# A change to a kernel

A Trainium2 kernel in raw Bass. Each change is traced through the code before it is run; then its result is given, and at the end why.

## The inputs

From the reference program:

~~~python
D_MODEL = 1024
BATCH = 1
SEQ = 128
DEPTH = 2
DEC_BATCH = 1
DEC_SEQ = 512
PAST_LEN = 128
GRID_W = 64
HY_W = D_MODEL // 2
HY_BANDS = 16
HY_FEAT = 1 + 2 * HY_BANDS
HY_HIDDEN = 64
SHORT_CONV = 3
SSM_W = D_MODEL // 2
SSM_HEAD_DIM = 64
SSM_HEADS = SSM_W // SSM_HEAD_DIM
SSM_GROUPS = 2
SSM_STATE = 64
SSM_CHUNK = 128
XBC_W = SSM_W + 2 * SSM_GROUPS * SSM_STATE
N_HEADS = 8
KV_HEADS = 2
HEAD_DIM = 64
Q_PER_KV = N_HEADS // KV_HEADS
ATT_W = N_HEADS * HEAD_DIM
KV_W = KV_HEADS * HEAD_DIM
WINDOW = 128
ATT_BLOCK = 128
BAND = ATT_BLOCK + 2 * WINDOW
ROPE_BASE = 10000.0
N_BRANCH = 3
FFN_HIDDEN = ((8 * D_MODEL + 3 * 256 - 1) // (3 * 256)) * 256
SPLIT_SIZES = (3 * HY_W, SSM_W, XBC_W, 2 * SSM_HEADS, ATT_W, KV_W, KV_W, N_BRANCH * D_MODEL)
SPLIT_IDX = tuple(int(s) for s in np.cumsum(SPLIT_SIZES)[:-1])
N_IN = sum(SPLIT_SIZES)
EPS = 1e-6
kernel_name = 'hybrid_dit_prefix_hyena_ssd_swa_step'
F32 = jnp.float32
~~~

The reference program's inputs, by name, type and shape:

~~~text
x_prompt: float32 [1, 128, 1024]
x_sample: float32 [1, 512, 1024]
c: float32 [1, 1024]
cache_k: float32 [1, 2, 128, 2, 64]
cache_v: float32 [1, 2, 128, 2, 64]
state_ssm: float32 [1, 2, 2, 8, 64, 64]
c_ctx: float32 [1024]
ada_w: float32 [2, 1024, 6144]
ada_b: float32 [2, 6144]
norm_mix_pre: float32 [2, 1024]
norm_mix_post: float32 [2, 1024]
norm_ffn_pre: float32 [2, 1024]
norm_ffn_post: float32 [2, 1024]
w_in: float32 [2, 1024, 6672]
hy_conv_w: float32 [2, 3, 1536]
hy_conv_b: float32 [2, 1536]
hy_w1: float32 [2, 33, 64]
hy_b1: float32 [2, 64]
hy_freq1: float32 [2, 64]
hy_w2: float32 [2, 64, 64]
hy_b2: float32 [2, 64]
hy_freq2: float32 [2, 64]
hy_w3: float32 [2, 64, 2048]
hy_decay: float32 [2, 2048]
hy_bias: float32 [2, 2, 512]
ssm_conv_w: float32 [2, 3, 768]
ssm_conv_b: float32 [2, 768]
ssm_a_log: float32 [2, 2, 8]
ssm_dt_bias: float32 [2, 2, 8]
ssm_d: float32 [2, 2, 8]
ssm_norm: float32 [2, 512]
attn_sink: float32 [2, 8]
hy_proj: float32 [2, 512, 1024]
ssm_proj: float32 [2, 512, 1024]
attn_proj: float32 [2, 512, 1024]
w_out: float32 [2, 1024, 1024]
ffn_w_gate: float32 [2, 1024, 2816]
ffn_w_up: float32 [2, 1024, 2816]
ffn_w_down: float32 [2, 2816, 1024]
~~~

## The kernel

This version passes the check below. Parts that the changes do not touch are left out, as marked.

~~~python
from contextlib import ExitStack
import numpy as np
import concourse.bass as bass
from concourse import mybir
ALU = mybir.AluOpType
ACT = mybir.ActivationFunctionType
F32 = mybir.dt.float32
F32R = mybir.dt.float32r
P = 128
D = 1024
DEPTH = 2
LP, LS = 128, 512
T = LP + LS
# ... lines 14 to 16 left out
HY_W = 512
BANDS = 16
FEAT = 1 + 2 * BANDS
HID = 64
HEADS, HD = 8, 64
KV = 2
WINDOW = 128
FF = 2816
KF = FF // P
EPS = 1e-6
NEG = -1.0e30
IN_HY, IN_Z, IN_XBC, IN_DT, IN_Q, IN_K, IN_V, IN_G = 0, 1536, 2048, 2816, 2832, 3344, 3472, 3600
N_IN = 6672
QT = 2
WB = KD * QT * P
RAW = 2
PARTS = 2
ADA_FIRST = 4
ADA_EARLY = 8
ADA_SSD, ADA_ATT = 4, 6
RING_SIZE = (RAW + 2 * PARTS) * WB
ADA_WB = 2 * WB
FPARTS = ((0, 6), (6, 6), (12, 6), (18, 4))
LAST = len(FPARTS) - 1
# ... lines 41 to 47 stand in the diff
               ("cos_odd_t", LS), ("sin_even_t", LS), ("sin_odd_t", LS)):
    CONST[_n] = (_at, _w)
    _at += _w
N_CONST = CONST["cos_even"][0]
N_FIRST = CONST["t_le_i"][0]
N_DFT = _at - N_CONST
LH = LS // 2
def latents_by_parity(a):
    return np.concatenate([a[..., 0::2], a[..., 1::2]], -1)
def constant_tables():
    c = np.zeros((P, N_CONST + N_DFT), np.float64)
    def put(name, a):
        at, w = CONST[name]
        c[:a.shape[0], at:at + w] = a.reshape(a.shape[0], -1)
    p, f = np.arange(P)[:, None], np.arange(P)[None]
    put("ident", (p == f) * 1.0)
    put("ones", np.ones((P, P)))
    put("t_le_i", (p <= f) * 1.0)
# ... lines 66 to 71 stand in the diff
            rot[m + 16, m] = -1.0
        else:
            rot[m - 16, m] = 1.0
    put("rotate", rot)
    nq = HD // 4
    inv = 10000.0 ** (-np.arange(nq) / nq)
    tok = np.arange(LS)
    pos = np.stack([tok // GRID_W, tok % GRID_W])
    ang = np.zeros((P, LS))
    for m in range(P):
        ang[m] = pos[(m % HD) // 32] * np.float32(inv[m % 16])
    put("cos", np.cos(ang))
    put("sin", np.sin(ang))
    before = np.where(f >= p, 0.0, NEG)
    after = np.where(f <= p, 0.0, NEG)
    zero = np.zeros((P, P))
    put("mask", np.concatenate([zero, before, zero, after], 1))
    put("mask_first", np.concatenate([zero, zero, after], 1))
    i = np.arange(LP)
    cosine, sine = np.cos(np.pi * np.outer(i, i) / LP), np.sin(np.pi * np.outer(i, i) / LP)
    forward, inverse = sine.copy(), sine.copy()
    forward[:, 0] = (-1.0) ** i
    inverse[0, :] = (-1.0) ** i
    put("dft_c_p", cosine)
    put("dft_s_p", forward)
    put("idft_s_p", inverse)
    u = np.arange(LH)
    lay = lambda a: a.reshape(2, P, LH).transpose(1, 0, 2)
    for parity, name in enumerate(("even", "odd")):
        angle = np.pi * np.outer(2 * u + parity, u) / LS
        cosine, sine = np.cos(angle), np.sin(angle)
        sine[:, 0] = (-1.0) ** u
        put("cos_" + name, lay(cosine))
        put("sin_" + name, lay(sine))
        put("sin_" + name + "_t", lay(sine.T))
    put("cos_odd_t", lay(cosine.T))
    w = np.stack([np.full(P, 1.0 / LP), np.full(P, 1.0 / LS), np.full(P, 1.0 / LS)], 1)
    w[0] *= (0.5, 0.5, 0.0)
    put("spec_w", w)
    t = np.concatenate([np.arange(LP) / LP, latents_by_parity(np.arange(LS) / LS)])
    put("neg_t", -t.reshape(NT, P).T)
    put("eps", np.full((P, 1), EPS))
    put("pick", np.stack([np.arange(P) % 32 == c for c in range(2)], 1) * 1.0)
    return c.astype(np.float32)
def filter_features():
    t = np.concatenate([np.arange(LP) / LP, latents_by_parity(np.arange(LS) / LS)])
    ang = 2.0 * np.pi * t[None] * np.arange(1, BANDS + 1)[:, None]
    return np.concatenate([t[None], np.cos(ang), np.sin(ang)]).astype(np.float32)
ROWS = {}
_at = 0
for _n, _w in (("mix_pre", 8), ("mix_post", 8), ("ffn_pre", 8), ("ffn_post", 8), ("hy_w", 36), ("hy_b", 12),
               ("ssm_w", 18), ("ssm_b", 6), ("ssm_norm", 4)):
    ROWS[_n] = (_at, _w)
    _at += _w
# ... lines 126 to 143 left out
def build(nc, A, O, known):
    tiles = ExitStack()
    with tiles:
        def sb(name, cols, rows=P):
            return tiles.enter_context(nc.sbuf_tensor(name, [rows, cols], F32))
# ... lines 149 to 151 left out
        def K(name, a=0, b=None, rows=P):
            at, w = CONST[name]
            if at >= N_CONST:
                return arena[0:rows, DFT_AT + at - N_CONST + a:DFT_AT + at - N_CONST + (w if b is None else b)]
            return const[0:rows, at + a:at + (w if b is None else b)]
        def tiled(t, base, n, w=T):
            return t[:, base:base + n * w].rearrange("p (n w) -> p n w", n=n)
        def sb_and_parts(name, cols):
            buffer = sb(name, cols)
            return buffer, nc.alloc_sbuf_tensor_at(name + "_parts", [P, cols], F32R, offset=nc.sbuf_base - 4 * cols)
# ... lines 162 to 164 left out
        ring, ring_parts = sb_and_parts("weights", RING_SIZE)
# ... lines 166 to 180 left out
        arena, arena_parts = sb_and_parts("arena", DFT_AT + (KD + 1) * T)
        ps = tiles.enter_context(nc.psum_tensor("ps", [P, 4 * 1024], F32))
        tensor_done, vector_done = sem("tensor_done"), sem("vector_done")
# ... lines 184 to 191 left out
        Tn, Vc, Sc, Gp = (Steps(known.get(e, {})) for e in "TVSG")
        def slot(s):
            return ps[:, 1024 * s:1024 * s + 1024]
        def tokens(s):
            return ps[:, 1024 * s + 512 - T // 2:1024 * s + 512 + T // 2]
# ... lines 197 to 207 left out
def programs(nc, A, O, env):
    K, tiled, xT, hT, ring, pcols, bcols, modTs = (
        env[n] for n in ("K", "tiled", "xT", "hT", "ring", "pcols", "bcols", "modTs"))
    scale_pres, gain_posts, condT, dt_bias, neg_a = (
        env[n] for n in ("scale_pres", "gain_posts", "condT", "dt_bias", "neg_a"))
    dskip2, dskip, sinks, arena, slot, tokens = (env[n] for n in ("dskip2", "dskip", "sinks", "arena", "slot", "tokens"))
    tensor_done, vector_done, scalar_done, pool_done = (env[n] for n in ("tensor_done", "vector_done", "scalar_done", "pool_done"))
# ... lines 215 to 223 left out
    Tn, Vc, Sc, Gp = (env[n] for n in ("Tn", "Vc", "Sc", "Gp"))
# ... lines 225 to 230 left out
    mrow = arena[:, 0:512 * ADA_FIRST]
    squares = [arena[:, 7000 + T * i:7000 + T * (i + 1)] for i in range(3)]
    h_hi = tiled(arena_parts, DFT_AT, KD)
    h_lo = [tiled(arena_parts, 10240, KD), tiled(normed_parts, 0, KD)]
    zg = tiled(arena, 0, 4)
    xbc = tiled(arena, 2560, 6)
    BT, CT = xbc[:, 4, :], xbc[:, 5, :]
    x_tok = arena[:, 6400:6400 + NT * 512].rearrange("p (c n) -> p c n", c=NT)
    B_tok = arena[:, 8960:8960 + T].rearrange("p (c n) -> p c n", c=NT)
    at = 8960 + T
    dts = arena[:, at:at + 80].rearrange("p (c m) -> p c m", c=NT)
    dA = arena[:, at + 80:at + 160].rearrange("p (c m) -> p c m", c=NT)
    w_end = arena[:, at + 160:at + 240].rearrange("p (r c h) -> p r c h", r=2, c=NT)
    chunk_decay = arena[:, at + 240:at + 280].rearrange("p (c r h) -> p c r h", c=NT, r=2)
    at += 280
    H = arena[:, at:at + 2048].rearrange("p (r c n) -> p r c n", r=2, c=4)
    H_end = arena[:, at + 2048:at + 2560].rearrange("p (r n) -> p r n", r=2)
    at += 2560
    SSD_AT = RAW * WB + T + 4096
    xdt = [[arena[:, at:at + 512], arena[:, at + 512:at + 1024]],
           [H_end.rearrange("p r n -> p (r n)"), ring[:, SSD_AT + 2560:SSD_AT + 3072]]]
    xw_at = at + 1024
    xw = [arena[:, at + 1024:at + 1536], arena[:, at + 1536:at + 2048]]
# ... lines 254 to 260 stand in the diff
    C_dec = [arena[:, a:a + 1024].rearrange("p (r n) -> p r n", r=2) for a in (at, xw_at)]
    E_acc = C_dec
    end_rows = arena[0:64, at:at + 1024]
    G_tri = [a.rearrange("p (r g n) -> p r g n", r=2, g=2)
             for a in (arena[:, at + 1024:at + 1536], ring[:, SSD_AT + 2048:SSD_AT + 2560])]
    at += 1536
    xskip = xbc[:, 0:4, :]
    assert at <= 20120
    ssmY = zg
    v_tok = arena[:, 2560:5120].rearrange("p (c n) -> p c n", c=NT)
    x2T = tiled(arena, 2560, 4)
    x1_tok = arena[:, 5120:7680].rearrange("p (c n) -> p c n", c=NT)
    fsum = arena[:, 7680:10240].rearrange("p (c n) -> p c n", c=NT)
    fdif = arena[:, 10240:12800].rearrange("p (c n) -> p c n", c=NT)
    Yr, Ys = fsum, fdif
    Kr = arena[:, 12800:15360].rearrange("p (c n) -> p c n", c=NT)
    Ks = arena[:, 15360:17920].rearrange("p (c n) -> p c n", c=NT)
    FILT_AT = RAW * WB
    hid2 = ring[:, FILT_AT:FILT_AT + T]
    w3 = [ring[:, FILT_AT + T + 1024 * i:FILT_AT + T + 1024 * i + 512] for i in range(2)]
    decay = [ring[:, FILT_AT + T + 1024 * i:FILT_AT + T + 1024 * (i + 1)].rearrange("p (r n) -> p r n", r=2) for i in (2, 3)]
    arg_2 = arena[:, 15360:15360 + T]
    feat = arena[0:FEAT, 16640:16640 + T]
    hid1 = arena[0:HID, 18440:18440 + T]
# ... lines 285 to 318 left out
    m_hi = [arena_parts[:, a + T * i:a + T * (i + 1)] for a in (5120, 0) for i in range(4)]
    mix = tiled(arena, DFT_AT, 8)
    A_WIDTH = [T * nf for _, nf in FPARTS]
    a_hi = [tiled(arena_parts, 0, nf) for _, nf in FPARTS]
    a_lo = [tiled(arena_parts, T * nf, nf) for _, nf in FPARTS]
    ffn_gate = [arena[:, a:a + T] for a in (18944, 19584, 15360, 16000)]
    PARTS_AT = {"z": (5120, 7168), "up0": (12800, 14848), "up1": (2560, 16896)}
    def k_major(a, lo, cols):
        return a[:, lo:lo + cols].rearrange("(k p) n -> p k n", p=P)
    blocks = []
    def block_of(name, kind, k, cols, src):
        blocks.append((name, kind, k, cols, src))
    ADA_LATER = range(ADA_EARLY, 24)
    IN_CHAIN = [j for j in ADA_LATER][:ADA_SSD]
    IN_ATTENTION = [j for j in ADA_LATER][ADA_SSD:ADA_SSD + ADA_ATT]
    IN_GATES = [j for j in ADA_LATER][ADA_SSD + ADA_ATT:]
    ada_order = []
    def layer_blocks(l):
        def w_in_block(name, kind, lo, cols=QT * P):
            block_of((l,) + name, kind, KD, cols, k_major(A["w_in"][l], lo, cols))
        def ada_block(owner, j):
            ada_order.append((owner, j))
            block_of((owner, "ada", j), "whole", KD, QT * P, k_major(A["ada_w"][owner], QT * P * j, QT * P))
        for j in range(2):
# ... lines 343 to 349 stand in the diff
            w_in_block(("hy", j), "whole", IN_HY + QT * P * j)
        for j in range(2):
            block_of((l, "q", j), "q", KD, QT * P, j)
        w_in_block(("kv",), "parts", IN_K)
        for j in IN_ATTENTION:
            ada_block(l, j)
        for b in range(3):
            for oq in range(4):
                w_in_block(("gate", oq, b), "parts", IN_G + D * b + QT * P * oq)
                if b == 2:
                    block_of((l, "proj", oq, b), "att", 4, QT * P, oq)
                else:
                    block_of((l, "proj", oq, b), "parts", 4, QT * P,
                             k_major((A["hy_proj"], A["ssm_proj"])[b][l], QT * P * oq, QT * P))
                if 4 * b + oq < len(IN_GATES):
                    ada_block(l, IN_GATES[4 * b + oq])
        for oq in range(4):
            block_of((l, "out", oq), "parts", KD, QT * P, k_major(A["w_out"][l], QT * P * oq, QT * P))
        for part_at, (f0, nf) in enumerate(FPARTS):
            for j in range(f0 // QT, (f0 + nf) // QT):
                for u in range(2):
                    block_of((l, "up", u, j), "parts", KD, QT * P,
                             k_major(A[("ffn_w_gate", "ffn_w_up")[u]][l], QT * P * j, QT * P))
                if l + 1 < DEPTH and 1 <= j <= ADA_EARLY:
                    ada_block(l + 1, j - 1)
            down = A["ffn_w_down"][l][f0 * P:(f0 + nf) * P, :]
            if part_at < LAST:
                for oq in range(4):
                    block_of((l, "down", part_at, oq), "parts", nf, QT * P, k_major(down, QT * P * oq, QT * P))
            else:
                for oh in range(2):
                    block_of((l, "down", part_at, oh), "parts", nf, 512, k_major(down, 512 * oh, 512))
# ... lines 382 to 384 left out
    split_blocks = [n for n, blk in enumerate(blocks) if blk[1] not in ("whole", "q")]
# ... lines 386 to 400 left out
    def raw_view(n):
        _, _, k, cols, _ = blocks[n]
        base = WB * (n % RAW)
        return ring[:, base:base + k * cols].rearrange("p (k n) -> p k n", k=k)
# ... lines 405 to 409 left out
    def part_view(m, low):
        _, _, k, cols, _ = blocks[split_blocks[m]]
# ... lines 412 to 415 left out
        return home[:, base:base + k * cols].rearrange("p (k n) -> p k n", k=k)
    def split_index(*name):
        return split_of[(Tn.layer,) + name]
    def weights(pe, *key):
        landed(pe, index[key])
        return raw_view(index[key])
# ... lines 422 to 425 left out
    def weight_parts(pe, *name):
        return weight_parts_of(pe, (Tn.layer,) + name)
    def split_hi(sc, m):
# ... lines 429 to 435 left out
        Sc(sc.copy(part_view(m, 0), raw_view(n)).then_inc(scalar_done, 1), "hi", m)
# ... lines 437 to 463 left out
    def used(*name):
        return Tn.known.get(("slot",) + Tn.key(*name), 0)
    HALVES = ((0, T // 2), (T // 2, T))
    def dense(pe, s, w, o, rhs):
        n = len(rhs)
        for k in range(n):
            for lo, hi in HALVES:
                m = pe.matmul(tokens(s)[:, lo:hi], w[:, k, o * P:(o + 1) * P], rhs[k][:, lo:hi], start=k == 0, stop=k == n - 1)
        return m
    def dense_half(pe, dst, w, at, rhs, half, after=None):
        (w_hi, w_lo), (x_hi, x_lo) = w, rhs
        lo, hi = HALVES[half]
# ... lines 476 to 483 left out
    def dense_group(pe, tiles, rhs, half, before, between, *done):
        x_hi, x_lo = rhs
        lo, hi = HALVES[half]
# ... lines 487 to 495 left out
    def dense_parts(pe, s, w, o, rhs, cols=P, after=None):
        (w_hi, w_lo), (x_hi, x_lo) = w, rhs
        n = len(x_hi)
        for k in range(n):
            if after:
                after(k)
            oc = slice(o * cols, (o + 1) * cols)
            for i, (a, x) in enumerate(((w_hi, x_hi), (w_hi, x_lo), (w_lo, x_hi))):
                for lo, hi in HALVES:
                    m = pe.matmul(tokens(s)[0:cols, lo:hi], a[:, k, oc], x[k][:, lo:hi],
                                  start=k == 0 and i == 0, stop=k == n - 1 and i == 2)
        return m
    def tile_list(t, n=KD):
        return [t[:, k, :] for k in range(n)]
    hk = tile_list(hT)
    h1 = (tile_list(h_hi), tile_list(h_lo[0]))
    h2 = (tile_list(h_hi), tile_list(h_lo[1]))
    def channel_sum(pe, name):
        pe.wait_ge(pool_done, Gp["sq", name])
        s = take(pe, "S", "ln", name)
        for lo, hi in HALVES:
            m = pe.matmul(tokens(s)[:, lo:hi], K("ones"), squares[0][:, lo:hi], start=True, stop=True)
        Tn(m.then_inc(tensor_done, 1), "sum", name)
    def rstd_of(sc, name, width):
        sc.wait_ge(tensor_done, Tn["sum", name])
        s = used("ln", name)
        Sc(sc.activation(lnvar, tokens(s), ACT.Ln, scale=1.0 / width, bias=K("eps")).then_inc(scalar_done, 1), "ln", name)
        sc.wait_ge(scalar_done, Sc["ln", name])
        Sc(sc.activation(rstd, lnvar, ACT.Exp, scale=-0.5).then_inc(scalar_done, 1), "rstd", name)
# ... lines 525 to 537 left out
    def one_sum(pe, s, src, half, first, last):
        lo, hi = HALVES[half]
        return pe.matmul(tokens(s)[:, lo:hi], K("ones"), src[:, lo:hi], start=first, stop=last)
# ... lines 541 to 561 left out
    def half_rstd(sc, q, which, half):
        sc.wait_ge(tensor_done, Tn["seam", q, "sum " + which, half])
        lo, hi = HALVES[half]
        src = tokens(used("seam", q, "rstd " + which, half))[:, lo:hi]
        Sc(sc.activation(lnvar[:, lo:hi], src, ACT.Ln, scale=1.0 / D, bias=K("eps"))
# ... lines 567 to 570 left out
    def x_square(sc, q, k, half):
        lo, hi = HALVES[half]
# ... lines 573 to 576 left out
    def modulate(sc, q, k, half):
        l, i = norm_of(q)
        sc.wait_ge(vector_done, Vc["seam", q, "xn", k, half])
        for lo, hi, c in SPANS[half]:
# ... lines 581 to 583 left out
        lo, hi = HALVES[half]
        Sc(sc.copy(h_hi[:, k, lo:hi], hT[:, k, lo:hi]).then_inc(scalar_done, 1), "seam", q, "h_hi", k, half)
    def residual(dve, q, k, half):
        l, i = q // 2, q % 2
        lo, hi = HALVES[half]
# ... lines 589 to 593 left out
        for lo, hi, c in SPANS[half]:
# ... lines 595 to 597 left out
    def normalize(dve, q, half):
        lo, hi = HALVES[half]
# ... lines 600 to 603 left out
    def low(dve, q, k, half):
        lo, hi = HALVES[half]
# ... lines 606 to 610 left out
    def closing_tensor(pe, q, weight, rhs, done_with):
        last = q == 2 * DEPTH - 1
        n = len(rhs[0])
        for o in range(full_tiles(q)):
            w, at = weight(o)
            s = take(pe, "S", "seam", q, "out", o)
            Tn(dense_parts(pe, s, w, at // P, rhs,
# ... lines 618 to 678 left out
    def opening_tensor(pe, q):
# ... lines 680 to 683 left out
        for half in range(2):
# ... lines 685 to 688 left out
            dense_group(pe, tiles, (h1, h2)[i], half,
# ... lines 690 to 703 left out
    with nc.Block() as block:
        @block.tensor
        def _(pe):
            def modulation_rows(s, w, cols):
                for i in range(2):
                    for q in range(4):
                        k = 4 * i + q
                        m = pe.matmul(slot(s)[32 * q:32 * q + 32, 0:cols], condT[:, k, :], w[:, k, :], start=i == 0, stop=i == 1)
                return m
            def ada_rows(pe, owner, j):
                w = weights(pe, owner, "ada", j)
# ... lines 715 to 717 left out
            def ada_columns(pe, owner, j):
# ... lines 719 to 721 left out
                for t in range(QT):
                    m = pe.matmul(slot(s)[:, 2 * t:2 * t + 2], rows[:, t * P:(t + 1) * P], K("pick"),
                                  start=True, stop=True)
                Tn(m.then_inc(tensor_done, 1), "mcol", owner, j)
            def rows_turned(pe, owner):
                pe.wait_ge(rows_in, 160 * (owner + 1))
                s = take(pe, "V", "pcol", owner)
                pe.transpose(slot(s)[:, 0:N_ROWS], prow[0:N_ROWS, :], K("ident", rows=N_ROWS)[:, 0:N_ROWS])
                pe.transpose(slot(s)[:, 512:560], brow[0:48, :], K("ident", 0, 48, 48))
                pe.wait_ge(hidden_in, 128 * (owner + 1))
                Tn(pe.transpose(slot(s)[:, 560:564], hrow, K("ident", 0, 4, 4)).then_inc(tensor_done, 1), "pcol", owner)
# ... lines 733 to 737 left out
            def first_columns(j):
                pe.wait_ge(scalar_done, Sc["mrow", "first", j])
                s = take(pe, "V", "mcol", "first", j)
                for t in range(4):
                    m = pe.matmul(slot(s)[:, 2 * t:2 * t + 2], mrow[:, 512 * j + t * P:512 * j + (t + 1) * P], K("pick"),
# ... lines 743 to 746 left out
            for k in range(KD):
                s = take(pe, "V", "xT", k)
                for n in range(NT):
                    m = pe.transpose(token_tiles(s)[:, n * P:(n + 1) * P], xrows[:, n, k * P:(k + 1) * P], K("ident"))
# ... lines 751 to 753 left out
            Tn(pe.transpose(slot(s)[:, 0:16], crow, K("ident", 0, 16, 16)).then_inc(tensor_done, 1), "cond")
# ... lines 755 to 761 left out
            first_columns(1)
            first_rows(2)
            first_columns(2)
            first_rows(3)
            first_columns(3)
            for l in range(DEPTH):
                at_layer(l)
                def hidden(n, lhs, rhs):
                    s = take(pe, "V", "arg", n)
                    for lo, hi in HALVES:
                        m = pe.matmul(tokens(s)[0:HID * n, lo:hi], lhs, rhs[:, lo:hi], start=True, stop=True)
                    Tn(m.then_inc(tensor_done, 1), "arg", n)
                opening_tensor(pe, 2 * l - 1)
                if l == 0:
                    pe.wait_ge(const_in, 16)
                pe.wait_ge(filt_in, 16 * (6 * l + 4))
                hidden(1, w1sb, feat)
                for o in range(6):
                    if o % QT == 0:
                        w = weight_parts(pe, "xbc", o // QT)
                    s = take(pe, "V", "conv", "xbc", o)
                    Tn(dense_parts(pe, s, w, o % QT, h1).then_inc(tensor_done, 1), "conv", "xbc", o)
                    if o % QT == QT - 1:
                        w_used("xbc", o // QT)
# ... lines 786 to 799 stand in the diff
                for i in range(8):
                    m = pe.transpose(slot(s)[:, 64 * i:64 * i + 64], init_rows[:, 128 * i:128 * (i + 1)], K("ident", 0, 64, 64))
                Tn(m.then_inc(tensor_done, 1), "H0")
                pe.wait_ge(scalar_done, Sc["xbc", 5])
                for c in range(NT):
                    s = take(pe, "V", "x_tok", c)
                    for o in range(5):
                        m = pe.transpose(slot(s)[:, 128 * o:128 * (o + 1)], xbc[:, o, c * P:(c + 1) * P], K("ident"))
                    Tn(m.then_inc(tensor_done, 1), "x_tok", c)
                pe.wait_ge(vector_done, Vc["dA"])
                s = take(pe, "S", "decays")
                for r, tri in enumerate(("t_gt_j", "t_lt_j")):
                    pe.matmul(slot(s)[:, 40 * r:40 * r + 40].rearrange("p (c h) -> p c h", c=NT), K(tri),
                              dA[:, :, 8 * r:8 * r + 8], start=True, stop=True)
                dAg = dA.rearrange("p c (r g h) -> p c r g h", r=2, g=2)
                for g in range(2):
                    for r in range(2):
                        m = pe.matmul(slot(s)[64 * g:64 * g + 64, 512 + 20 * r:532 + 20 * r].rearrange("p (c h) -> p c h", c=NT),
                                      K("ones", 0, 64), dAg[:, :, r, g, :], start=True, stop=True)
                Tn(m.then_inc(tensor_done, 1), "decays")
                def decay_sums(c, r):
                    pe.wait_ge(pool_done, Gp["dA_tri", c, r])
                    s = take(pe, "S", "seg", c, r)
                    for half in range(2):
                        m = pe.matmul(slot(s)[:, 512 * half:512 * half + 512], K(("t_gt_j", "t_lt_j")[r]),
                                      dA_tri[:, r, 512 * half:512 * half + 512], start=True, stop=True)
                    Tn(m.then_inc(tensor_done, 1), "seg", c, r)
                    if c >= 1:
                        s = take(pe, "S", "acc", c, r)
                        for g in range(2):
                            m = pe.matmul(slot(s)[64 * g:64 * g + 64, 0:512], K("ones", 0, 64),
# ... lines 831 to 854 left out
                for r in range(2):
                    for hh in range(4):
                        m = pe.transpose(slot(s)[0:64, 512 * r + 128 * hh:512 * r + 128 * hh + 128],
                                         H_end[:, r, 64 * hh:64 * hh + 64], K("ident"))
# ... lines 859 to 892 left out
                def q_projection(o):
                    w = weights(pe, l, "q", o // QT)
                    s = take(pe, "S", "q", o, reuse=(l, "U", 1, "p") if o == 0 else (l, "U", 1, 0, ("cos", "sin")[o - 1]) if o < 3
                             else (l, "q", 1))
                    Tn(dense(pe, s, w, o % QT, hk).then_inc(tensor_done, 1), "q", o)
# ... lines 898 to 930 left out
                def hy_project(o):
                    w = weights(pe, l, "hy", o // QT)
                    s = take(pe, "V", "conv", "hy", o)
                    Tn(dense(pe, s, w, o % QT, hk).then_inc(tensor_done, 1), "conv", "hy", o)
                    if o % QT == QT - 1:
                        w_used("hy", o // QT)
                def turn(b, o):
# ... lines 938 to 941 left out
                    for c in range(NT):
                        src = raw[:, 0:LP] if c == 0 else by_parity[:, (c - 1) // 2, P * ((c - 1) % 2):P * ((c - 1) % 2) + P]
                        m = pe.transpose(token_tiles(s)[:, c * P:(c + 1) * P], src, K("ident"))
# ... lines 945 to 986 left out
                def turned_pairs(o):
# ... lines 988 to 990 left out
                    Tn(pe.matmul(slot(s)[:, 0:512], K("rotate"), src[:, LP:T], start=True, stop=True)
# ... lines 992 to 1013 left out
                w = weight_parts(pe, "kv")
                for o, name in enumerate((("q", 4), ("vT",))):
                    s = take(pe, "S", *name)
                    Tn(dense_parts(pe, s, w, o, h2, after=None if o else h2_tile("att")).then_inc(tensor_done, 1), *name)
# ... lines 1018 to 1021 left out
                for c in range(NT):
                    m = pe.transpose(token_tiles(s)[:, c * P:(c + 1) * P], vT[:, c * P:(c + 1) * P], K("ident"))
# ... lines 1024 to 1026 left out
                pe.transpose(slot(s)[:, 0:P], kc_rows, K("ident"))
                Tn(pe.transpose(slot(s)[:, 512:640], kT[:, 0:P], K("ident")).then_inc(tensor_done, 1), "kcT")
# ... lines 1029 to 1041 left out
                def turn_probs(n):
# ... lines 1043 to 1045 left out
                    for g in range(2):
                        for j in range(n_keys(b)):
                            m = pe.transpose(slot(s)[:, 512 * g + 128 * j:512 * g + 128 * (j + 1)],
                                             S_sb[n % 3][:, g, 128 * j:128 * (j + 1)], K("ident"))
# ... lines 1050 to 1076 left out
                for b in range(3):
                    for oq in range(4):
                        w = weight_parts(pe, "gate", oq, b)
                        for o in range(QT):
                            s = take(pe, "S", "gate", oq, b, o)
                            Tn(dense_parts(pe, s, w, o, h2).then_inc(tensor_done, 1), "gate", oq, b, o)
                        w_used("gate", oq, b)
                        w = weight_parts(pe, "proj", oq, b)
                        for o in range(QT):
                            s = take(pe, "V", "proj", oq, b, o)
                            Tn(dense_parts(pe, s, w, o, (y_hi[b], tile_list(y_lo[b], 4)),
# ... lines 1088 to 1095 left out
                closing_tensor(pe, 2 * l, lambda o: (weight_parts(pe, "out", o // QT), P * (o % QT)), (m_hi, tile_list(m_lo)),
                               lambda o, half: w_used("out", o // QT) if half and o % QT == QT - 1 else None)
                opening_tensor(pe, 2 * l)
                for i, (f0, nf) in enumerate(FPARTS):
                    for j in range(max(1, f0 // QT), (f0 + nf) // QT):
                        for u, name in enumerate(("fgate", "fup")):
                            w = weight_parts(pe, "up", u, j)
                            for o in range(QT):
                                s = take(pe, "SV"[u], name, QT * j + o)
                                Tn(dense_parts(pe, s, w, o, h2).then_inc(tensor_done, 1), name, QT * j + o)
# ... lines 1106 to 1113 left out
                    if i < LAST:
                        for o in range(KD):
                            if o % QT == 0:
                                w = weight_parts(pe, "down", i, o // QT)
                            s = take(pe, "V" if i else "S", "down", i, o)
                            Tn(dense_parts(pe, s, w, o % QT, a_parts,
# ... lines 1120 to 1123 left out
                closing_tensor(pe, 2 * l + 1, lambda o: (weight_parts(pe, "down", LAST, o // 4), P * (o % 4)), a_parts,
                               lambda o, half: w_used("down", LAST, o // 4) if half and o % 4 == 3 else None)
            for n in range(NT):
                pe.wait_ge(vector_done, Vc["seam", 2 * DEPTH - 1, "x", KD - 1, int(n >= 2)])
                s = take(pe, "SV"[n >= 3], "out row", n)
                for k in range(KD):
                    m = pe.transpose(slot(s)[:, k * P:(k + 1) * P], xT[:, k, n * P:(n + 1) * P], K("ident"))
                Tn(m.then_inc(tensor_done, 1), "out row", n)
        @block.vector
        def _(dve):
# ... lines 1134 to 1169 left out
            for j in range(ADA_FIRST):
                modulation(0, 4 * j, 4, "first", j)
            dve.wait_ge(vector_done, Vc["mcol", "first", ADA_FIRST - 1])
            pre_gain(0, 0)
            for b in range(2):
                split_lo(dve, split_of[0, "z", b])
            for l in range(DEPTH):
                at_layer(l)
                pcol, bcol, modT = pcols[l], bcols[l], modTs[l]
                opening_vector(dve, 2 * l - 1, [split_index("xbc", 0)])
                if l == 0:
                    dve.wait_ge(const_in, 16)
                dve.wait_ge(rowvec_in, 64 * (l + 1))
                for e in range(2):
                    half = slice(64 * e, 64 * e + 64)
                    Vc(dve.tensor_tensor(dskip[half, :], dskip2[half, e:8:2], dskip2[half, 8 + e:16:2], ALU.add)
                       .then_inc(vector_done, 1), "dskip")
                dve.wait_ge(scalar_done, Sc["exp_a"])
                Vc(dve.tensor_scalar(neg_a[:, :], neg_a[:, :], -1.0, None, ALU.mult).then_inc(vector_done, 1), "neg_a")
                def row(name, k, rows=1):
                    return pcol[:, ROWS[name][0] + k:ROWS[name][0] + k + rows]
                def arg(n):
                    dve.wait_ge(tensor_done, Tn["arg", n])
# ... lines 1193 to 1199 stand in the diff
                    pi = float(np.nextafter(np.float32(np.pi), np.float32(0)))
                    dve.wait_ge(vector_done, Vc.count)
                    Vc(dve.tensor_scalar(turns, h, float(np.float32(1 / TWO_PI)), big, ALU.mult, ALU.add).then_inc(vector_done, 1))
                    dve.wait_ge(vector_done, Vc.count)
                    Vc(dve.tensor_scalar(turns, turns, -big, None, ALU.add).then_inc(vector_done, 1))
                    for part_ in (hi, lo):
                        dve.wait_ge(vector_done, Vc.count)
                        Vc(dve.scalar_tensor_tensor(out=h, in0=turns, scalar=-part_, in1=h, op0=ALU.mult, op1=ALU.add)
                           .then_inc(vector_done, 1))
                    dve.wait_ge(vector_done, Vc.count)
                    Vc(dve.tensor_scalar(h, h, pi, -pi, ALU.min, ALU.max).then_inc(vector_done, 1), "arg_in", n)
                arg(1)
                split_lo(dve, split_index("xbc", 1))
                def conv(kind, o, dst, name):
                    dve.wait_ge(tensor_done, Tn["conv", kind, o])
                    src = tokens(used("conv", kind, o))
                    n = {"xbc": 6, "hy": 12}[kind]
                    tag = {"xbc": "ssm", "hy": "hy"}[kind]
                    w = [row(tag + "_w", n * j + o) for j in range(3)]
                    Vc(dve.tensor_scalar(dst, src, w[1], row(tag + "_b", o), ALU.mult, ALU.add).then_inc(vector_done, 1))
                    for lo, hi in ((0, LP), (LP, T)):
                        dve.wait_ge(vector_done, Vc.count)
                        Vc(dve.scalar_tensor_tensor(out=dst[:, lo + 1:hi], in0=src[:, lo:hi - 1], scalar=w[0],
                                                    in1=dst[:, lo + 1:hi], op0=ALU.mult, op1=ALU.add).then_inc(vector_done, 1))
                        dve.wait_ge(vector_done, Vc.count)
                        Vc(dve.scalar_tensor_tensor(out=dst[:, lo:hi - 1], in0=src[:, lo + 1:hi], scalar=w[2],
                                                    in1=dst[:, lo:hi - 1], op0=ALU.mult, op1=ALU.add).then_inc(vector_done, 1))
# ... lines 1227 to 1233 stand in the diff
                        arg(2)
                dve.wait_ge(tensor_done, Tn["dt_tok"])
                raw = slot(used("dt_tok"))[:, 0:80].rearrange("p (c m) -> p c m", c=NT)
                v, e, u = sp_a, sp_b, sp_c
                v3 = v.rearrange("p (c m) -> p c m", c=NT)
                Vc(dve.tensor_tensor(v3, raw, dt_bias[:, :].unsqueeze(1).broadcast_to([P, NT, 16]), ALU.add)
                   .then_inc(vector_done, 1), "dt_tok")
                dve.wait_ge(vector_done, Vc.count)
                Vc(dve.scalar_tensor_tensor(out=e, in0=v, scalar=-1.0, in1=v, op0=ALU.mult, op1=ALU.min)
                   .then_inc(vector_done, 1), "dt_abs")
                dve.wait_ge(scalar_done, Sc["dt_exp"])
                Vc(dve.tensor_scalar(u, e, 1.0, None, ALU.add).then_inc(vector_done, 1), "dt_u")
                dve.wait_ge(vector_done, Vc.count)
                dve.wait_ge(tensor_done, Tn["H0"])
                flat = dts.rearrange("p c m -> p (c m)")
                dAf = dA.rearrange("p c m -> p (c m)")
                Vc(dve.scalar_tensor_tensor(out=e, in0=u, scalar=-1.0, in1=e, op0=ALU.add, op1=ALU.subtract)
                   .then_inc(vector_done, 1))
                Vc(dve.reciprocal(dAf, u).then_inc(vector_done, 1), "u_inverse")
                dve.wait_ge(vector_done, Vc.count)
                Vc(dve.tensor_tensor(e, e, dAf, ALU.mult).then_inc(vector_done, 1))
                dve.wait_ge(vector_done, Vc.count)
                Vc(dve.scalar_tensor_tensor(out=flat, in0=v, scalar=0.0, in1=e, op0=ALU.max, op1=ALU.subtract)
# ... lines 1257 to 1279 left out
                def masked_scores(c):
                    dve.wait_ge(tensor_done, Tn["G", c])
                    s = used("G", c)
                    for r, tri in enumerate(("t_le_i", "t_ge_i")):
# ... lines 1284 to 1515 left out
                for b in range(3):
                    for oq in range(4):
                        split_lo(dve, split_index("gate", oq, b) + 1)
                        split_lo(dve, split_index("proj", oq, b) + 1)
                        for o in range(QT):
# ... lines 1521 to 1533 left out
                            Vc(dve.tensor_tensor(dst, sig[g % 3], tokens(used("proj", oq, b, o)), ALU.mult)
# ... lines 1535 to 1555 left out
                for half, (lo, hi) in enumerate(HALVES):
# ... lines 1557 to 1569 left out
                for i, (f0, nf) in enumerate(FPARTS):
                    for j in range(f0 // QT, (f0 + nf) // QT):
# ... lines 1572 to 1574 left out
                        for f in range(QT * j, QT * (j + 1)):
# ... lines 1576 to 1579 left out
                            Vc(dve.tensor_tensor(act[f % 2], ffn_gate[f % 4], tokens(used("fup", f)), ALU.mult)
# ... lines 1581 to 1592 left out
                    for o in range(KD):
                        if o % QT == 0:
                            split_lo(dve, split_index("down", i, o // QT) + 1)
                        if i:
                            dve.wait_ge(tensor_done, Tn["down", i, o])
                            dve.wait_ge(vector_done, Vc["down", i - 1, o]) if i > 1 else dve.wait_ge(scalar_done, Sc["down", 0, o])
                            Vc(dve.tensor_tensor(mix2[:, o, :], mix2[:, o, :], tokens(used("down", i, o)), ALU.add)
# ... lines 1600 to 1604 left out
                def last_part(o, half):
                    lo, hi = HALVES[half]
# ... lines 1607 to 1629 left out
        def _(sc):
            def ada_rows(sc, owner, j):
# ... lines 1632 to 1635 left out
                Sc(sc.copy(mod_rows[n % 2][:, :], slot(used("mrow", owner, j))[:, 0:QT * P])
                   .then_inc(scalar_done, 1), "mrow", owner, j)
            def first_rows(j):
                sc.wait_ge(tensor_done, Tn["mrow", "first", j])
                Sc(sc.copy(mrow[:, 512 * j:512 * (j + 1)], slot(used("mrow", "first", j))[:, 0:512])
# ... lines 1641 to 1645 left out
                for half in range(2):
                    x_square(sc, -1, k, half)
            first_rows(0)
            first_rows(1)
            for half in range(2):
                half_rstd(sc, -1, "n", half)
            for j in range(2, ADA_FIRST):
                first_rows(j)
            for b in range(2):
                split_hi(sc, split_of[0, "z", b])
            for l in range(DEPTH):
                at_layer(l)
                opening_scalar(sc, 2 * l - 1, [split_index("xbc", 0)])
                if l == 0:
                    sc.wait_ge(const_in, 16)
                sc.wait_ge(rowvec_in, 64 * (l + 1))
                Sc(sc.activation(neg_a[:, :], neg_a[:, :], ACT.Exp).then_inc(scalar_done, 1), "exp_a")
                for half, (lo, hi) in enumerate(HALVES):
                    sc.wait_ge(tensor_done, Tn["seam", 2 * l - 1, "group", half])
                    for o in range(4):
                        which = ("first", "second")[o // 2]
                        src = pair_tile(used("seam", 2 * l - 1, which, half), o % 2)
                        Sc(sc.activation(zg[:, o, lo:hi], src, ACT.Silu).then_inc(scalar_done, 1), "seam", 2 * l - 1, which, half)
                sc.wait_ge(vector_done, Vc["arg_in", 1])
# ... lines 1670 to 1681 stand in the diff
                sc.wait_ge(vector_done, Vc["dt_abs"])
                Sc(sc.activation(sp_b, sp_b, ACT.Exp).then_inc(scalar_done, 1), "dt_exp")
                sc.wait_ge(vector_done, Vc["u_inverse"])
                Sc(sc.activation(sp_c, sp_c, ACT.Ln).then_inc(scalar_done, 1), "dt_ln")
                sc.wait_ge(tensor_done, Tn["decays"])
                s = used("decays")
                Sc(sc.activation(w_end.rearrange("p r c h -> p (r c h)"), slot(s)[:, 0:80], ACT.Exp).then_inc(scalar_done, 1))
                Sc(sc.activation(chunk_decay.rearrange("p c r h -> p r c h"),
                                 slot(s)[:, 512:552].rearrange("p (r c h) -> p r c h", r=2, c=NT), ACT.Exp)
                   .then_inc(scalar_done, 1), "decays")
                for c in range(NT):
                    if c == 1:
                        for j in IN_CHAIN:
                            ada_rows(sc, l, j)
                    for r in range(2):
                        sc.wait_ge(tensor_done, Tn["seg", c, r])
                        if c >= 2:
                            sc.wait_ge(tensor_done, Tn["y", c - 2])
                        Sc(sc.activation(E_seg[c % 2][:, r, :], slot(used("seg", c, r)), ACT.Exp).then_inc(scalar_done, 1), "seg", c, r)
                        if c == 2 and r == 0:
                            sc.wait_ge(state_out, 64 * (l + 1))
                        if c:
                            sc.wait_ge(tensor_done, Tn["acc", c, r])
                            Sc(sc.activation(E_acc[c % 2][:, r, :], slot(used("acc", c, r))[:, 0:512], ACT.Exp)
# ... lines 1706 to 1723 left out
                    sc.wait_ge(tensor_done, Tn["K", i, "p"])
# ... lines 1725 to 1735 left out
                            sc.wait_ge(tensor_done, Tn["K", i, a, kind])
# ... lines 1737 to 1744 left out
                def q_kept(o):
                    sc.wait_ge(tensor_done, Tn["q", o])
                    Sc(sc.copy(qT[o] if o < 4 else kT, tokens(used("q", o))).then_inc(scalar_done, 1), "q", o)
                def odd_sums(i):
                    for a in range(2):
                        for kind, dst in zip(("cos", "sin"), U_odd[a]):
# ... lines 1751 to 1753 left out
                            if a == 0 and kind == "sin":
                                Sc(sc.copy(U_mid, slot(used("U", i, a, kind))[0:1, 0:512]).then_inc(scalar_done, 1))
                            Sc(sc.copy(dst, slot(used("U", i, a, kind))[:, 512:1024]).then_inc(scalar_done, 1), "U_odd", i, a)
                sc.wait_ge(vector_done, Vc["ssmY", 3])
                for b in range(2):
                    for o in range(4):
# ... lines 1760 to 1765 left out
                        Sc(sc.copy(dst, token_tiles(used("turn", b, o)).rearrange("p (c n) -> p c n", c=NT)).then_inc(scalar_done, 1), "turn", b, o)
# ... lines 1767 to 1778 left out
                for k in range(KD):
                    Sc(sc.copy(h_hi[:, k, :], hT[:, k, :]).then_inc(scalar_done, 1), "h_hi", "att", k)
                q_kept(4)
                sc.wait_ge(tensor_done, Tn["vT"])
                Sc(sc.copy(vT, tokens(used("vT"))).then_inc(scalar_done, 1), "vT")
                sc.wait_ge(tensor_done, Tn["v"])
                Sc(sc.copy(v_att.rearrange("p c n -> p (c n)"), token_tiles(used("v"))).then_inc(scalar_done, 1), "v")
                sc.wait_ge(tensor_done, Tn["kcT"])
                s = used("kcT")
                Sc(sc.copy(k_rows, slot(s)[:, 512:640]).then_inc(scalar_done, 1), "k_rows")
                Sc(sc.copy(kcT, slot(s)[:, 0:P]).then_inc(scalar_done, 1), "kcT")
# ... lines 1790 to 1797 left out
                def probs_turned(n):
# ... lines 1799 to 1804 left out
                    Sc(sc.copy(PT_sb[n % 3][:, :, 0:w], src[:, :, 0:w]).then_inc(scalar_done, 1), "PT", n)
# ... lines 1806 to 1815 left out
                def merged_high(oq):
                    for m in range(QT * oq, QT * (oq + 1)):
                        sc.wait_ge(pool_done, Gp["merged", m, 2])
                        Sc(sc.copy(m_hi[m], merged[:, m, :]).then_inc(scalar_done, 1), "m_hi", m)
                def branch_high(b):
# ... lines 1821 to 1826 left out
                    for k in range(4):
                        Sc(sc.copy(y_hi[b][k], (hyY, ssmY, attY)[b][:, k, :]).then_inc(scalar_done, 1), "y_hi", b, k)
                branch_high(0)
                order = [(oq, b, o) for b in range(3) for oq in range(4) for o in range(QT)]
                for g, (oq, b, o) in enumerate(order):
# ... lines 1832 to 1836 left out
                    Sc(sc.activation(sig[g % 3], tokens(used("gate", oq, b, o)), ACT.Sigmoid)
# ... lines 1838 to 1847 left out
                def mixed(o, lo, hi, src, *which):
                    Sc(sc.copy(mix[:, o, lo:hi], src).then_inc(scalar_done, 1))
                    Sc(sc.activation(hT[:, o, lo:hi], src, ACT.Square).then_inc(scalar_done, 1), "seam", 2 * l, "branch sq", o, *which)
                def mixed_half(o, half):
                    sc.wait_ge(tensor_done, Tn["seam", 2 * l, "tile", o, half])
                    mixed(o, *HALVES[half], pair_tile(used("seam", 2 * l, "pair", o // 2, half), o % 2), half)
                    Sc.mark("seam", 2 * l, "pair", o // 2, half)
                for o in range(4):
# ... lines 1856 to 1858 left out
                    mixed(o, 0, T, tokens(used("seam", 2 * l, "out", o)))
# ... lines 1860 to 1873 left out
                for half, (lo, hi) in enumerate(HALVES):
# ... lines 1875 to 1878 left out
                for i, (f0, nf) in enumerate(FPARTS):
                    for j in range(f0 // QT, (f0 + nf) // QT):
                        if j:
                            split_hi(sc, split_index("up", 0, j) + 1)
                            for f in range(QT * j, QT * (j + 1)):
# ... lines 1884 to 1886 left out
                                Sc(sc.activation(ffn_gate[f % 4], tokens(used("fgate", f)), ACT.Silu)
                                   .then_inc(scalar_done, 1), "fgate", f)
                            split_hi(sc, split_index("up", 1, j) + 1)
                        for f in range(QT * j, QT * (j + 1)):
                            sc.wait_ge(vector_done, Vc["fup", f])
                            Sc(sc.copy(a_hi[i][:, f - f0, :], act[f % 2]).then_inc(scalar_done, 1), "a_hi", f)
# ... lines 1893 to 1896 left out
                    for o in range(KD):
                        if o % QT == 0:
                            split_hi(sc, split_index("down", i, o // QT) + 1)
                        if i == 0:
                            sc.wait_ge(tensor_done, Tn["down", i, o])
                            Sc(sc.copy(mix2[:, o, :], tokens(used("down", i, o))).then_inc(scalar_done, 1), "down", i, o)
                q = 2 * l + 1
                def branch_square(o, half):
                    lo, hi = HALVES[half]
# ... lines 1906 to 1925 left out
            for n in range(3):
                sc.wait_ge(tensor_done, Tn["out row", n])
                Sc(sc.copy(yrows[:, n, :], slot(used("out row", n))).then_inc(scalar_done, 1), "out row", n)
        @block.gpsimd
        def _(pool):
            for l in range(DEPTH):
# ... lines 1932 to 1935 left out
                for c in range(NT):
                    for r in range(2):
                        if c >= 1:
                            pool.wait_ge(tensor_done, Tn["acc", c - 1, r] if c > 1 else Tn["seg", 0, r])
                        tri = K(("t_le_i", "t_ge_i")[r]).unsqueeze(1).broadcast_to([P, HEADS, P])
# ... lines 1941 to 1995 left out
                for k in range(4, KD - 1):
                    pool.wait_ge(scalar_done, Sc["seam", 2 * l, "branch sq", k, 0])
                    add_square(2 * l, k, *HALVES[0])
                for k in range(1, KD - 1):
                    pool.wait_ge(scalar_done, Sc["seam", 2 * l + 1, "branch sq", k, 0])
                    add_square(2 * l + 1, k, *HALVES[0])
        @block.sync
        def _(sp):
# ... lines 2004 to 2036 left out
            for l in range(DEPTH):
# ... lines 2038 to 2083 left out
                for n, (key, kind, k, cols, src) in enumerate(blocks):
# ... lines 2085 to 2093 left out
                        sp.wait_ge(tensor_done, Tn["used", n - RAW])
# ... lines 2095 to 2126 left out
def kernel(**inputs):
    import concourse.bacc as bacc
    from concourse.bass_utils import run_bass_kernel_spmd as run
    arrays = {f"in_{n}_dram": np.ascontiguousarray(inputs[n]) for n in INPUTS}
# ... lines 2131 to 2142 left out
~~~

## The check

Each version is built for the chip and then run in the instruction-level simulator with its race detector on. The run must end, and the outputs must be finite and agree with the reference within bounds. A version can fail by a data race, a semaphore race, a deadlock, NaN or inf, wrong values, a read of memory that it has not written, or a refusal by the build. The simulator fills memory that was never written with NaN and refuses most reads of bytes that still belong to an earlier tile.

## Change 1, to the kernel above

~~~diff
--- before.py
+++ after.py
@@ -41,7 +41,7 @@
 TWO_PI = 2.0 * np.pi
 CONST = {}
 _at = 0
-for _n, _w in (("ident", P), ("ones", P), ("eps", 1), ("pick", 2), ("t_le_i", P), ("t_ge_i", P), ("t_gt_j", P), ("t_lt_j", P), ("rotate", P),
+for _n, _w in (("ident", P), ("ones", P), ("eps", 1), ("pick", 2), ("t_le_i", P), ("t_ge_i", P), ("t_gt_j", P), ("t_lt_j", P), ("rotate", P), ("gather", 16),
                ("cos", LS), ("sin", LS), ("mask", 512), ("mask_first", 384), ("dft_c_p", P), ("dft_s_p", P),
                ("idft_s_p", P), ("spec_w", 3), ("neg_t", NT),
                ("cos_even", LS), ("cos_odd", LS), ("sin_even", LS), ("sin_odd", LS),
@@ -66,6 +66,7 @@
     put("t_ge_i", (p >= f) * 1.0)
     put("t_gt_j", (p > f) * 1.0)
     put("t_lt_j", (p < f) * 1.0)
+    put("gather", (p % 32 == np.arange(16)[None]) * 1.0)
     rot = np.zeros((P, P))
     for m in range(P):
         if m % 32 < 16:
@@ -254,7 +255,7 @@
     at += 2048
     dA_tri = arena[:, at:at + 2048].rearrange("p (r n) -> p r n", r=2)
     E_seg = [a.rearrange("p (r n) -> p r n", r=2) for a in (arena[:, at + 2048:at + 4096], ring[:, SSD_AT:SSD_AT + 2048])]
-    dt_row = arena[0:16, at:at + T]
+    dt_row = arena[:, at:at + T]
     init_rows = arena[0:64, 19720:20744]
     sp_a, sp_b, sp_c = (arena[:, at + 3072 + 80 * i:at + 3152 + 80 * i] for i in range(3))
     at += 4096
@@ -343,7 +344,7 @@
             w_in_block(("z", j), "parts", IN_Z + QT * P * j)
         for j in range(3):
             w_in_block(("xbc", j), "parts", IN_XBC + QT * P * j)
-        w_in_block(("dt",), "parts", IN_DT, 16)
+        w_in_block(("dt",), "whole", IN_DT, 32)
         for j in IN_CHAIN:
             ada_block(l, j)
         for j in range(6):
@@ -786,14 +787,19 @@
                     if o == 2:
                         pe.wait_ge(scalar_done, Sc["hid", 1])
                         hidden(2, w2_twice, hid1)
-                w = weight_parts(pe, "dt")
+                w = weights(pe, l, "dt")
                 s = take(pe, "S", "dt_row")
-                Tn(dense_parts(pe, s, w, 0, h1, cols=16).then_inc(tensor_done, 1), "dt_row")
+                for lo, hi in HALVES:
+                    for k in range(2):
+                        for q in range(4):
+                            m = pe.matmul(tokens(s)[32 * q:32 * q + 32, lo:hi], w[:, 2 * q + k, :], hk[2 * q + k][:, lo:hi],
+                                          start=k == 0, stop=k == 1)
+                Tn(m.then_inc(tensor_done, 1), "dt_row")
                 w_used("dt")
                 s = take(pe, "V", "dt_tok")
                 pe.wait_ge(scalar_done, Sc["dt_row"])
                 for c in range(NT):
-                    m = pe.transpose(slot(s)[:, 16 * c:16 * c + 16], dt_row[:, c * P:(c + 1) * P], K("ident", 0, 16, 16))
+                    m = pe.matmul(slot(s)[:, 16 * c:16 * c + 16], dt_row[:, c * P:(c + 1) * P], K("gather"), start=True, stop=True)
                 Tn(m.then_inc(tensor_done, 1), "dt_tok")
                 pe.wait_ge(state_in, 64 * (l + 1))
                 s = take(pe, "V", "H0")
@@ -1193,7 +1199,7 @@
                     h, turns, n_rows = (hid1, arg_2)[n - 1], arg_k[0:HID * n, :], HID * n
                     b, fr = (bcol[0:n_rows, 48 + 2 * (n - 1) + i:49 + 2 * (n - 1) + i] for i in range(2))
                     Vc(dve.tensor_scalar(h, tokens(used("arg", n))[0:n_rows, :], b, fr, ALU.add, ALU.mult)
-                       .then_inc(vector_done, 1))
+                       .then_inc(vector_done, 1), "arg", n)
                     big = 1.5 * 2.0 ** 23
                     hi = float(np.float32(6.28125))
                     lo = float(np.float32(TWO_PI - hi))
@@ -1227,7 +1233,7 @@
                     Vc.mark("conv", kind, o); Vc.mark(*name)
                 for o in range(6):
                     if o % QT == 0:
-                        if o:
+                        if o == QT:
                             split_lo(dve, split_index("xbc", o // QT) + 1)
                     conv("xbc", o, xbc[:, o, :], ("conv4", "xbc", o))
                     if o == 2:
@@ -1670,12 +1676,12 @@
                 Sc(sc.activation(hid1, hid1, ACT.Sin).then_inc(scalar_done, 1), "hid", 1)
                 split_hi(sc, split_index("xbc", 1))
                 for o in range(6):
-                    if o and o % QT == 0:
+                    if o == QT:
                         split_hi(sc, split_index("xbc", o // QT) + 1)
                     sc.wait_ge(vector_done, Vc["conv4", "xbc", o])
                     Sc(sc.activation(xbc[:, o, :], xbc[:, o, :], ACT.Silu).then_inc(scalar_done, 1), "xbc", o)
                 sc.wait_ge(tensor_done, Tn["dt_row"])
-                Sc(sc.copy(dt_row, tokens(used("dt_row"))[0:16, :]).then_inc(scalar_done, 1), "dt_row")
+                Sc(sc.copy(dt_row, tokens(used("dt_row"))).then_inc(scalar_done, 1), "dt_row")
                 sc.wait_ge(vector_done, Vc["arg_in", 2])
                 Sc(sc.activation(hid2, arg_2, ACT.Sin).then_inc(scalar_done, 1), "hid", 2)
                 sc.preload_act_table_set("natural_log_exp_and_others")
~~~

### Trace

1. The hunks, in order.
- `CONST` gains `("gather", 16)` after `rotate`, so `N_CONST` and every later offset grow by 16 columns.
- `put("gather", ...)` fills it.
- `dt_row` goes from 16 to 128 partitions of `arena[:, at:at + T]`.
- Block `("dt",)` becomes `"whole"` and 32 columns wide.
- PE: `dense_parts` becomes 16 fp32 matmuls into four quadrants, and five transposes become five matmuls against `gather`.
- DVE: the first op of `arg` is named `"arg", n`.
- DVE and ScalarE: the split at `o == 4` is dropped.
- ScalarE: the `dt_row` copy takes all partitions.

2. `gather`: does it land before it is read? `gather` lies after `t_le_i`, so it is past `N_FIRST` and before `cos_even`, and `K` returns `const[0:128, at:at + 16]`. PE runs `pe.wait_ge(const_in, 16)` at `l == 0`, before `hidden(1, ...)` and far before dt_tok. The DMA lines are left out, but `t_gt_j` and `rotate`, its neighbours, lie in the same span. The table is `p % 32 == i`, shape [128, 16], which `put` accepts. Growth is 64 bytes per partition; the total cannot be formed from the printed lines.

3. The block. `k_major(A["w_in"][l], 2816, 32)` covers columns 2816 to 2847 of 6672: in bounds, with 16 columns of dt and 16 of q. Its raw view is 8*32 = 256 columns inside a 2048-column slot. The key is `(l, "dt")`, and `weights(pe, l, "dt")` looks up exactly that and calls `landed`. Release is by `w_used("dt")` after the `Tn(... "dt_row")` increment. The `hy` blocks are also `"whole"` and are released by `w_used("hy", ...)`, so the helper serves this kind. The SP queue has `sp.wait_ge(tensor_done, Tn["used", n - RAW])`; its condition is left out.

4. Can the raw ring deadlock? Block order is xbc0, xbc1, xbc2, dt, ada. dt's slot comes free when xbc1 is split, which DVE and ScalarE do before their conv loops. The ada block two places later needs dt used by PE. PE reaches dt after conv 5, and conv 5 needs xbc2 split at `o == 2`. No wait points forward.

5. The splits. `split_blocks` drops `"whole"`, so `split_index("xbc", 1) + 1` is still xbc2 at `o == QT`. At `o == 4` the old code split dt; now the successor of xbc2 would be kv, and the call is dropped. Both engines drop it alike. Where kv is split is left out.

6. The parts ring. Split blocks per layer were 2+3+1+1+12+12+4+22+14 = 71 and become 70. kv was m = 6 in layer 0 and 77 in layer 1; now it is 5 and 75. xbc0 was 2 and 73; now 2 and 72. Against the scratch: `hid2` begins at ring column 4096 and could overlap xbc2's parts. ScalarE writes it after `sc.wait_ge(tensor_done, Tn["dt_row"])`, and PE issues dt_row after every xbc matmul. The Trainium skill's tensor engine page says matmuls complete in program order, so those reads are over.

7. The dt_row matmuls. `tokens(s)` is columns 192 to 831 of a 1024-column slot; the halves are 192..511 in the first bank and 512..831 in the second, so no output crosses a bank. First trips: k=0, q=0..3 use weight tiles 0, 2, 4, 6 with `start`; then k=1 uses 1, 3, 5, 7 and adds. The second half does the same. All eight tiles are covered once. Shapes: lhsT [128, 32], rhs [128, 320], out [32, 320] at partitions 0, 32, 64, 96.
Do the four open groups in one bank clear each other? The PSUM page of the Trainium skill says that `first_mm` clears the bank over the quadrants it writes, and that groups in different quadrants are independent. Each group owns one quadrant. By that page different column tiles may access one bank at the same time and different row tiles may not, but every matmul here contracts over all 128 rows.

8. Is `hk` ready? `hk` is hT, where the old code read `h1`. ScalarE's `Sc(sc.copy(h_hi[:, k, lo:hi], hT[:, k, lo:hi])...)` reads hT itself, and PE has consumed h_hi for z and xbc, so the hT writes are complete by then. hT must still be intact: `hy_project` reads `hk` later in the layer, and the printed overwrite in `mixed` comes after that.

9. PSUM slot reuse after the lost waits. The old `weight_parts(pe, "dt")` waited on DVE's low split, issued after conv 3 and hence after `arg(2)`. That wait is gone. With four slots in rotation the takes run arg 1, conv 0, 1, 2, arg 2, conv 3, 4, 5, dt_row: dt_row lands on arg 2's slot. Can it overwrite PSUM that `arg(2)` still reads? The only PSUM read there is `dve.tensor_scalar(h, tokens(used("arg", n))...)`, and the change names precisely that step `"arg", n`, the name given to `take(pe, "V", "arg", n)`. `take` is left out, but the V conv slots are released through `Vc.mark("conv", kind, o)`, the same naming. This closes it, and without a cycle: DVE reaches `arg(2)` after conv 2, which needs nothing from dt_row. For arg 1 PE already waits on `Sc["hid", 1]`.
The next takes, dt_tok and H0, land on the slots of conv 3 and conv 4, whose marks release them.

10. The wider `dt_row`. at = 8960+640+280+2560+2048 = 14488, so dt_row is 14488..15127. `h_lo[0]` is 10240..15359, so rows 16..127 now overwrite tiles 6 and 7 of it. Readers are the z matmuls of `dense_group` and the xbc `dense_parts`, all before dt_row on PE; the copy waits on `Tn["dt_row"]`. `arg_2` starts at 15360, `feat` at 16640, `hid1` at 18440, `init_rows` at 19720, `sp_a` at 17560: no overlap. `dA_tri` shares the columns; its input dA comes from DVE after `dve.wait_ge(tensor_done, Tn["dt_tok"])`, by which time PE has read dt_row. Pool's first waits are left out, yet it must have dA.
The copy reads 128 PSUM partitions, all written: four quadrants of 32.

11. dt_tok. PE waits on `Sc["dt_row"]`. Each matmul has lhsT [128, 128], rhs `gather` [128, 16], out [128, 16] at 16c. Output column i sums partitions i, 32+i, 64+i, 96+i, the four partial sums of dt column i; the q columns meet zeros and are finite. Five `start` groups share a bank at disjoint columns and none accumulates further, so clearing bits leaves data alone. DVE reads `[:, 0:80]` as (5, 16), which matches. All operands are fp32, so precision is no worse than the split form.

12. Weighing. Arithmetic, bounds, quadrants and lifetimes close on printed lines. The riskiest access is dt_row's PSUM write onto arg 2's slot, closed by `.then_inc(vector_done, 1), "arg", n)`. Residual risk lies in the omitted `take`, the DMA release condition and the placement of the kv split; if one fails, a data race would come first. The forecast is a pass.

Verdict before the run: it passes the check (chance of passing: 86 in 100).

### Result

The version passed the check. It also gave the right result on a Trainium2 chip.

## Why change 1 passed

A near version failed with a data race:

~~~text
PsumBankConflict: PSUM bank conflict (core 0): PE WRITE(ps) and the earlier DVE READ(ps) both use PSUM bank 0, partitions 0-31, and nothing orders them: the earlier instruction is DVE instruction #79 and engine PE is only synchronized with DVE instructions through #78.
[cut]
~~~

From that version to this one:

~~~diff
--- before.py
+++ after.py
@@ -1200,5 +1200,5 @@
                     b, fr = (bcol[0:n_rows, 48 + 2 * (n - 1) + i:49 + 2 * (n - 1) + i] for i in range(2))
                     Vc(dve.tensor_scalar(h, tokens(used("arg", n))[0:n_rows, :], b, fr, ALU.add, ALU.mult)
-                       .then_inc(vector_done, 1))
+                       .then_inc(vector_done, 1), "arg", n)
                     big = 1.5 * 2.0 ** 23
                     hi = float(np.float32(6.28125))
~~~

The place most easily broken is PSUM reuse. The change removes `weight_parts(pe, "dt")`, and with it PE's wait for DVE's low split of dt, issued at `o == 4`, after `arg(2)`. That wait protected the unnamed first op of `arg(2)` in the kernel before the change; for `arg(1)` PE waits on `Sc["hid", 1]`.

With slots taken in rotation, the order is arg 1, conv 0, 1, 2, arg 2, conv 3, 4, 5, dt_row. dt_row is the ninth take, on the slot of the fifth, arg 2. `.then_inc(vector_done, 1), "arg", n)` gives the DVE read the name under which `take(pe, "V", "arg", n)` took the slot, so that the later take of that slot, dt_row's, has a step to wait for.

The near version lacks only that name. Its message reports a PE write and an earlier DVE read in bank 0, partitions 0-31, with PE synchronized through #78 and the reader being #79. Conv 5 reuses conv 2's slot, so #78 is likely conv 2's last op and #79 the first op of `arg(2)`, which follows it directly. The message names neither. Partitions 0-31 fit the q = 0 matmul, `32 * q:32 * q + 32`.

The rule, from the message and the PSUM page: two engines on one bank and quadrant must be ordered.

The trace in hindsight. The forecast was right. Step 9 decided it: it named the lost wait, counted dt_row onto arg 2's slot and quoted the DVE read and the new name `"arg", n` that restores the order. The near version's message bears it out.

Recounted: 71 split blocks become 70, kv is 5 and 75, `dt_row` spans 14488 to 15127, `tokens(s)` columns 192 to 831.

Step 9 rested on the left-out `take`, step 2 on the left-out constant load, step 4 on the release condition, steps 5 and 6 on kv's unseen split, and step 10 on Pool's unseen first waits. The pass settles these doubts for the simulator. The reported chip run gave the right result.

To carry over. When a change removes a weight-split wait ahead of a PSUM slot take, list every earlier reader of that slot on the other engine and check that each has a named step for the take to wait on.
